# A change to a kernel

A Trainium2 kernel in raw Bass. Each change is traced through the code before it is run; then its result is given, and at the end why.

## The inputs

From the reference program:

~~~python
D_MODEL = 1024
BATCH = 1
SEQ = 512
DEPTH = 1
GRID_W = 64
CTX_LEN = 256
FF_HALF = 2816
F_GROUPS = 4
F_GROUP_DIM = 128
F_WIDTH = F_GROUPS * F_GROUP_DIM
M_HEADS = 4
M_HEAD_DIM = 256
M_WIDTH = M_HEADS * M_HEAD_DIM
CONV_K = 3
CHUNK = 128
N_ADA = 9
EPS = 1e-6
COL_F = 0
COL_Q = COL_F + F_WIDTH
COL_K = COL_Q + M_WIDTH
COL_V = COL_K + M_WIDTH
COL_O = COL_V + M_WIDTH
COL_GATES = COL_O + M_WIDTH
COL_BR = COL_GATES + 4 * M_HEADS
IN_WIDTH = COL_BR + 2 * D_MODEL
DN_HEADS = 8
DN_HEAD_DIM = 128
DN_DIM = DN_HEADS * DN_HEAD_DIM
DN_CHUNK = 64
CONV_WIDTH = 4
SGU_GROUPS = 8
SGU_GROUP_DIM = 128
SGU_DIM = SGU_GROUPS * SGU_GROUP_DIM
SGU_CHUNK = 128
N_GROUPS = 4
EXPERTS_PER_GROUP = 4
N_EXPERTS = N_GROUPS * EXPERTS_PER_GROUP
TOP_K_IN_GROUP = 2
EXPERT_FF = 256
DEEPNORM_ALPHA = (2.0 * DEPTH) ** 0.25
DEEPNORM_BETA = (8.0 * DEPTH) ** -0.25
LN_EPS = 1e-5
NORM_EPS = 1e-6
PROJ_SIZES = (3 * DN_DIM, DN_DIM, DN_HEADS, DN_HEADS, 2 * SGU_DIM, D_MODEL, D_MODEL)
def setup_inputs(seed=0):
    out = dict(first_inputs(seed))
    for name, value in second_inputs(seed + 1).items():
        if name != "x":
            out[name + "_2"] = value
    return out
def setup_inputs(seed=0):
    import zlib
    import numpy as np
    out = dict(_drawn_inputs(seed))
    spreads = {}
    factors = {'conv_b': 36.957,
     'head_g': 2.782,
     'sgu_ln_g_2': 5.486,
     'sgu_ln_b_2': 30.532,
     'router_group_b_2': 6.702,
     'router_expert_b_2': 29.398,
     'ln2_b_2': 2.851,
     'dn_norm_g_2': 2.803,
     'spatial_b_2': 2.76}
    for name, (base, spread) in spreads.items():
        noise = np.random.default_rng([zlib.crc32(name.encode()), seed]).standard_normal(out[name].shape)
        drawn = base * np.exp(spread * noise) if base else spread * noise
        out[name] = __import__('jax').numpy.asarray(drawn.astype(out[name].dtype))
    for name, factor in factors.items():
        out[name] = (out[name] * factor).astype(out[name].dtype)
    return out
~~~

## The kernel

This version passes the check below. Parts that the changes do not touch are left out, as marked.

~~~python
import numpy as np
import concourse.bass as bass
from concourse import mybir
F32 = mybir.dt.float32
F32R = mybir.dt.float32r
ALU = mybir.AluOpType
ACT = mybir.ActivationFunctionType
ds = bass.ds
P = 128
D = 1024
KT = D // P
T = 512
TC = 256
W = T + TC
FFH = 2816
HTILES = FFH // P // 2
ADA = 9
MH = 4
DH = 256
# ... lines 20 to 24 left out
EPS = 1e-6
LN_EPS = 1e-5
# ... lines 27 to 31 left out
RING_RAW, RING_W = 6, 6
ALPHA = 2.0 ** 0.25
# ... lines 34 to 39 left out
TMP = CONST + 4608
MAIN = TMP + 5 * W * 4 + 1024
# ... lines 42 to 46 left out
PARAM_AT = {}
_at = 0
for _n, _s in PARAM_SIZES:
    PARAM_AT[_n] = _at
# ... lines 51 to 58 left out
START = {}
# ... lines 60 to 66 left out
class Stage:
    def __init__(self, e, name):
        self.e, self.nc, self.name, self.used = e, e.nc, name, []
    def sem(self, name):
        s = self.nc.alloc_semaphore(f"{self.name}_{name}")
        self.used.append(s)
        return s
    def sb(self, name, shape, offset, dt=F32):
        size = int(np.prod(shape[1:])) * 4
        assert offset + size <= LIMIT, (self.name, name, offset + size - LIMIT)
        return self.nc.alloc_sbuf_tensor_at(f"{self.name}_{name}", shape, dt, offset=offset)
    def close(self):
        for s in self.used:
            self.nc.gpsimd.sem_clear(s)
        for s in self.e.cleared:
            self.nc.release_semaphore(s)
        self.e.cleared = self.used
def slots(eng, a, b, body, straight=False):
    at = 0
    for name, n, _ in STREAM:
# ... lines 87 to 103 left out
    sp, e.loaded_upto = (e.loaded_upto, min(upto + 2, NSLOTS)), max(e.loaded_upto, min(upto + 2, NSLOTS))
# ... lines 105 to 114 left out
def feed_pool(e, pool, span):
# ... lines 116 to 144 left out
        at = (n * kt + k) * P
# ... lines 146 to 157 left out
        bank = e.bank[2 * p + t // 2] if t < NCH else e.bank[4 + p]
# ... lines 159 to 166 left out
def parts_of(w):
    return [(slice(0, T), 0)] + ([(slice(T, W), 1)] if w == W else [])
NSTRIP = 4
SLOT = 2 * P
EARLY = 9
PER_STEP = 3
class Conditioning:
    def __init__(self, e):
        self.e, self.st = e, Stage(e, "cond")
        self.SC = self.st.sb("sc", [P, KT, 32], MAIN + 141312)
        self.PS = self.st.sb("ps", [P, 2], MAIN + 142336)
        self.ring = [self.st.sb(f"ring{r}", [P, KT * SLOT], MAIN + r * 8192) for r in range(PER_STEP)]
        self.part = [self.st.sb(f"part{r}", [P, SLOT], TMP + 4 * W * 4 + r * SLOT * 4) for r in range(4)]
        self.landed = [self.st.sem(f"landed{r}") for r in range(PER_STEP)]
        self.used, self.parted, self.turned, self.mixed, self.chain = (
            self.st.sem(n) for n in ("used", "parted", "turned", "mixed", "chain"))
        self.steps = (ADA * D // SLOT - EARLY) // PER_STEP
        assert EARLY + PER_STEP * self.steps == ADA * D // SLOT
    def product(self, out, w):
        for k in range(KT):
            q = 32 * (k % NSTRIP)
            last = self.e.nc.tensor.matmul(out[q:q + 32, :], self.SC[:, k, :], w[:, k * SLOT:(k + 1) * SLOT],
                                           start=k < NSTRIP, stop=k >= KT - NSTRIP)
        return last
    def turn(self, out, part):
        for t in range(2):
            last = self.e.nc.tensor.matmul(out[:, 2 * t:2 * t + 2], part[:, t * P:(t + 1) * P], self.PS[:, :],
                                           start=True, stop=True)
        return last
    def shift(self, n0, n, src):
        at = PARAM_AT["b_ada"] + 2 * n0
        return self.e.nc.vector.tensor_tensor(
            self.e.mods[:, 2 * n0:2 * (n0 + n), :], src.rearrange("p (m s) -> p m s", s=2),
            self.e.params[:, at:at + 2 * n].unsqueeze(2).to_broadcast([P, 2 * n, 2]), ALU.add)
    def gains(self, before, after):
        e, V = self.e, self.e.nc.vector
# ... lines 203 to 212 left out
    def out(self, r):
        return self.e.bank[6 + r // 2][:, (r % 2) * SLOT:(r % 2 + 1) * SLOT]
    def sp(self, sp, i):
        for r in range(PER_STEP):
            if i > 1:
                sp.wait_ge(self.used, PER_STEP * (i - 2) + r + 1)
            sp.dma_start(self.ring[r][:, :], self.e.dram["w_ada"][EARLY + PER_STEP * (i - 1) + r]
                         ).then_inc(self.landed[r], 16)
    def pe(self, pe, i):
        if i > 1:
            pe.wait_ge(self.parted, PER_STEP * (i - 1))
            for r in range(PER_STEP):
                n = PER_STEP * (i - 2) + r
                last = self.turn(self.e.bank[7][:, SLOT + 4 * r:SLOT + 4 * r + 4], self.part[n % 4])
            last.then_inc(self.turned, 1)
        if i <= self.steps:
            for r in range(PER_STEP):
                pe.wait_ge(self.landed[r], 16 * i)
                if i > 1 and r == PER_STEP - 1:
                    pe.wait_ge(self.mixed, i - 1)
                self.product(self.out(r), self.ring[r]).then_inc(self.used, 1)
    def act(self, act, i):
        if i <= self.steps:
            for r in range(PER_STEP):
                n = PER_STEP * (i - 1) + r
                act.wait_ge(self.used, PER_STEP * i)
                if n >= 4:
                    act.wait_ge(self.turned, (n - 4) // PER_STEP + 1)
                self.e.nc.scalar.activation(self.part[n % 4][:, :], self.out(r), ACT.Copy).then_inc(self.parted, 1)
    def dve(self, dve, i):
        if i > 1:
            dve.wait_ge(self.turned, i - 1)
            self.shift(EARLY + PER_STEP * (i - 2), PER_STEP, self.e.bank[7][:, SLOT:SLOT + 4 * PER_STEP]
                       ).then_inc(self.mixed, 1)
# ... lines 247 to 355 stand in the diff
        if squares:
            self.sq = [st.sb(f"run_sq{r}", [P, w], TMP + r * W * 4) for r in range(2)]
            self.squared = st.sem("run_squared")
        self.acc = st.sb("run_acc", [P, w], TMP + 4 * W * 4)
        self.summed = st.sem("run_summed")
    def dve_start(self, dve):
        self.e.nc.vector.memset(self.acc[:, :], 0.0).then_inc(self.summed, 1)
    def act(self, act, y, i, p, g):
        if self.squares:
            act.wait_ge(self.e.acc_free, g + 1)
            self.e.nc.scalar.activation(self.sq[p][:, :], y, ACT.Square).then_inc(self.squared, 1)
    def dve(self, dve, y, i, p, g):
        if self.squares:
            dve.wait_ge(self.squared, i + 1)
        else:
            dve.wait_ge(self.e.acc_free, g + 1)
        dve.wait_ge(self.summed, i + 1)
        self.e.nc.vector.tensor_tensor(self.acc[:, :], self.acc[:, :], self.sq[p][:, :] if self.squares else y, ALU.add
                                       ).then_inc(self.summed, 1)
class NormFront:
    def __init__(self, e, name, w, y, uh, ul, acc=None, post=None, pre=None, rstd=None, store=None):
        self.e, self.st, self.w, self.y, self.uh, self.ul = e, Stage(e, name), w, y, uh, ul
        self.acc, self.post, self.pre, self.store = acc, post, pre, store
        self.t = [self.st.sb(f"t{r}", [P, w], TMP + r * W * 4) for r in range(2)]
        self.sq = [self.st.sb(f"sq{r}", [P, w], TMP + (2 + r) * W * 4) for r in range(2)]
        self.ring = self.t + self.sq
        self.r = rstd if rstd is not None else self.st.sb("r", [P, w], TMP + 4 * W * 4)
        self.mean_ready, self.std_ready, self.rstd_ready, self.scaled, self.added, self.squared, self.sq_summed, \
            self.normed, self.hi_ready, self.lo_ready, self.stored = (self.st.sem(n) for n in (
                "mean_ready", "std_ready", "rstd_ready", "scaled", "added", "squared", "sq_summed", "normed",
                "hi_ready", "lo_ready", "stored"))
    def sp(self, sp):
        if self.store is not None:
            sp.wait_ge(self.added, KT)
            sp.dma_start(self.store, self.y[:, :, 0:T]).then_inc(self.stored, 16)
            sp.wait_ge(self.stored, 16)
    def pe(self, pe):
# ... lines 393 to 398 left out
        last.then_inc(self.mean_ready, 1)
        if self.pre is not None:
            pe.wait_ge(self.std_ready, 1)
            for k in range(KT):
                pe.wait_ge(self.squared, k + 1)
# ... lines 404 to 407 left out
    def act(self, act):
        nc, e = self.e.nc, self.e
        def root():
            for c, s in parts_of(self.w):
                last = nc.scalar.activation(self.r[:, c], e.bank[6 + s][:, 0:c.stop - c.start], ACT.Sqrt,
                                            bias=e.eps[:, 0:1])
# ... lines 414 to 428 left out
        if self.pre is not None:
            for k in range(KT):
                act.wait_ge(self.normed, k + 1)
                for c, s in parts_of(self.w):
                    last = nc.scalar.activation(self.uh[:, k, c], self.ring[k % 4][:, c], ACT.Identity,
                                                bias=e.mods[:, 3 * self.pre * KT + k, s:s + 1])
                last.then_inc(self.hi_ready, 1)
    def dve(self, dve):
        nc, e, y, t = self.e.nc, self.e, self.y, self.t
        def scale(k, gain, j, done, t):
# ... lines 439 to 446 left out
        if self.post is not None:
# ... lines 448 to 450 left out
            for k in range(KT):
# ... lines 452 to 455 left out
                dve.wait_ge(self.scaled, k + 1)
# ... lines 457 to 463 left out
        if self.pre is not None:
            ring = self.ring
            scale(0, e.gs, self.pre, self.normed, ring)
            for k in range(KT):
                if k + 1 < KT:
                    scale(k + 1, e.gs, self.pre, self.normed, ring)
                dve.wait_ge(self.hi_ready, k + 1)
# ... lines 471 to 474 left out
                last.then_inc(self.lo_ready, 1)
    def lo_of_out(self, dve, k):
        dve.wait_ge(self.hi_ready, k + 1)
        self.e.nc.vector.tensor_tensor(self.ul[:, k, :], self.y[:, k, :], self.uh[:, k, :].bitcast(F32), ALU.subtract
                                       ).then_inc(self.lo_ready, 1)
def tile_at(t, i):
    return t[:, i, :] if isinstance(i, int) else t[:, ds(i, 1), :].rearrange("p a w -> p (a w)")
def ffn(e, name, up, down, w, htiles, uh, ul, y, hid_at, front=None, late_load=None, cond=None):
    st = Stage(e, name)
# ... lines 484 to 488 left out
    silu_ready, hi_ready, lo_ready, loaded = (st.sem(n) for n in ("silu_ready", "hi_ready", "lo_ready", "loaded"))
# ... lines 490 to 493 left out
    with nc.Block() as block:
        @block.sync
        def _(sp):
            if front is not None:
                front.sp(sp)
            fed = sp_span[0]
            if cond is not None:
                for i in range(1, cond.steps + 1):
                    feed_sp(e, sp, (fed, fed + 1))
                    if i == 1:
                        sp.wait_ge(front.normed, KT)
                    fed += 1
                    cond.sp(sp, i)
            feed_sp(e, sp, (fed, sp_span[1]))
            if late_load is not None:
                sp.wait_ge(e.slot_done, START[f"{up}1"][1])
                sp.dma_start(late_load[0][:, :, :], late_load[1]).then_inc(loaded, 16)
# ... lines 511 to 516 stand in the diff
            if front is not None:
                front.pe(pe)
            for half in range(2):
                def up_slot(nm, i, p, g, ih, gh, ready=None):
                    pe_slot_begin(e, pe, g)
                    pe_feature_major(e, p, KT, 2, uh, ul, ctx, ready=ready).then_inc(e.slot_done, 1)
                g0, g1 = START[f"{up}{half}"]
                if front is not None and half == 0:
                    slots(pe, g0, g0 + 1, lambda *s: up_slot(*s, ready=lambda k: pe.wait_ge(front.lo_ready, k + 1)))
                    if cond is not None:
                        for g in range(g0 + 1, g1):
                            slots(pe, g, g + 1, up_slot)
                            if g - g0 <= cond.steps + 1:
                                cond.pe(pe, g - g0)
                    else:
                        slots(pe, g0 + 1, g1, up_slot)
                else:
                    slots(pe, g0, g1, up_slot)
# ... lines 535 to 538 left out
                slots(pe, d0, d0 + 1, lambda *s: down_slot(*s, ready=lambda k: pe.wait_ge(lo_ready, htiles * half + k + 1)))
                slots(pe, d0 + 1, d1, down_slot)
        @block.scalar
        def _(act):
            if front is not None:
                front.act(act)
            for half in range(2):
                def silu_slot(nm, i, p, g, ih, gh):
# ... lines 547 to 554 left out
                    nc.scalar.activation(tile_at(hh, i), v[p][:, :], ACT.Copy).then_inc(hi_ready, 1)
# ... lines 556 to 613 left out
class Product:
    def __init__(self, seg, pe_body, act_body=None, dve_body=None, ready=None, act_start=None, dve_start=None,
                 sp_start=None, sp_end=None, stages=(), straight=False):
        self.straight = straight
        self.seg, self.pe_body, self.act_body, self.dve_body, self.ready = seg, pe_body, act_body, dve_body, ready
        self.act_start, self.dve_start, self.sp_start, self.sp_end, self.stages = (
            act_start, dve_start, sp_start, sp_end, stages)
# ... lines 621 to 655 left out
        def _(sp):
            products_sp(e, sp, runs, sp_span)
            for r in runs:
                if r.sp_end is not None:
                    r.sp_end(sp)
        @block.gpsimd
        def _(pool):
            feed_pool(e, pool, pool_span)
        @block.tensor
        def _(pe):
            products_pe(e, pe, runs)
        @block.scalar
        def _(act):
            products_act(e, act, runs)
        @block.vector
        def _(dve):
            products_dve(e, dve, runs)
    for r in runs:
        for st in r.stages:
            st.close()
def project_1(e, uh, ul, K, Q, V, XF, bias_tok, front, rows):
    st = Stage(e, "proj")
    nc = e.nc
    raw = [st.sb(f"raw{n}", [P, W], TMP + n * W * 4) for n in range(2)]
# ... lines 680 to 682 left out
    GR = rows.GR
# ... lines 684 to 688 left out
    with nc.Block() as block:
        @block.sync
        def _(sp):
            front.sp(sp)
            sp.wait_ge(front.lo_ready, KT)
            sp.dma_start(bias_tok[:, :], e.dram["bias_tok"]).then_inc(bias_in, 16)
            sp.dma_start(e.dram["uh_s"], uh[:, :, 0:T].bitcast(F32)).then_inc(spilled, 16)
            sp.dma_start(e.dram["ul_s"], ul[:, :, 0:T].bitcast(F32)).then_inc(spilled, 16)
            feed_sp(e, sp, sp_span)
            sp.wait_ge(spilled, 32)
        @block.gpsimd
        def _(pool):
            feed_pool(e, pool, pool_span)
        @block.tensor
        def _(pe):
# ... lines 704 to 718 left out
            x0, x1 = START["wxf"]
# ... lines 720 to 723 left out
        def _(act):
# ... lines 725 to 730 left out
            nc.scalar.activation(GR[:, T:W], e.bank[4 + g0 % 2][:, 0:TC], ACT.Identity,
                                 bias=e.params[:, at:at + 1]).then_inc(e.acc_free, 1)
            def features(dst, w, bias_at, conv_at, m0):
                def body(nm, i, p, g, ih, gh):
                    act.wait_ge(e.slot_done, g + 1)
                    for n in range(2):
                        last = nc.scalar.activation(raw[n][:, 0:T], e.bank[2 * p + n][:, :], ACT.Identity,
                                                    bias=column(bias_at, i, n))
# ... lines 739 to 756 left out
        def _(dve):
# ... lines 758 to 802 left out
            x0, x1 = START["wxf"]
# ... lines 804 to 816 left out
class Fourier:
    def __init__(self, e, XF, yh, yl, at, c_at, uh, ul):
        self.e, self.st, self.XF, self.yh, self.yl, self.uh, self.ul = e, Stage(e, "four"), XF, yh, yl, uh, ul
        sb = self.st.sb
# ... lines 821 to 823 left out
        self.const_in, self.ab_psum, self.ab_ready, self.y_psum, self.y_ready, self.hi_ready, self.lo_ready, self.u_in = (
            self.st.sem(n) for n in ("const_in", "ab_psum", "ab_ready", "y_psum", "y_ready", "hi_ready", "lo_ready",
                                     "u_in"))
# ... lines 827 to 857 left out
    def act(self, act):
        nc, e = self.e.nc, self.e
        for n in range(8):
            act.wait_ge(self.ab_psum, n + 1)
            nc.scalar.activation(self.AB[:, n // 4, n % 4, :], e.bank[n % 2][:, :], ACT.Copy).then_inc(self.ab_ready, 1)
        for gc in range(4):
            act.wait_ge(self.y_ready, gc + 1)
            nc.scalar.activation(self.yh[:, gc, :], self.y[gc % 2][:, :], ACT.Copy).then_inc(self.hi_ready, 1)
    def dve(self, dve):
        nc, e = self.e.nc, self.e
        for gc in range(4):
            dve.wait_ge(self.y_psum, gc + 1)
            nc.vector.tensor_copy(self.y[gc % 2][:, :], e.bank[2 + gc % 2][:, :]).then_inc(self.y_ready, 1)
            dve.wait_ge(self.hi_ready, gc + 1)
            nc.vector.tensor_tensor(self.yl[:, gc, :], self.y[gc % 2][:, :], self.yh[:, gc, :].bitcast(F32), ALU.subtract
                                    ).then_inc(self.lo_ready, 1)
STEPS = [[(T + P * j, None) for j in range(NCC)] + [(P * j, j) for j in range(NCH)],
         [(T + P * j, None) for j in reversed(range(NCC))] + [(P * j, j) for j in reversed(range(NCH))]]
class ScanRows:
    def __init__(self, e, GR, LF, B, RM, ZERO, MP, GC, AE):
        self.e, self.st = e, Stage(e, "rows")
        self.GR, self.LF, self.B, self.RM, self.ZERO, self.MP, self.GC, self.AE = GR, LF, B, RM, ZERO, MP, GC, AE
        self.pre_ready, self.abs_ready, self.exp_ready, self.ln_ready, self.rows_ready, self.col_psum, self.col_ready, \
            self.chain = (self.st.sem(n) for n in ("pre_ready", "abs_ready", "exp_ready", "ln_ready", "rows_ready",
                                                   "col_psum", "col_ready", "chain"))
        self.linked = 0
        self.cut = [[(slice(32 * d, 32 * d + MH), slice(c, c + P)) for c, _ in STEPS[d]] for d in range(2)]
# ... lines 885 to 903 left out
    def dve_sums(self, dve):
        nc, R, link = self.e.nc, 36, self.link
        GR, LF, B, RM, ZERO = self.GR, self.LF, self.B, self.RM, self.ZERO
# ... lines 907 to 917 left out
    def dve_step(self, dve, j):
        nc, link, walk = self.e.nc, self.link, self.walk
        GR, LF, B, RM, MP = self.GR, self.LF, self.B, self.RM, self.MP
# ... lines 921 to 931 left out
    def dve_rows(self, dve):
        B, RM = self.B, self.RM
        self.e.nc.vector.scalar_tensor_tensor(B[:, :], B[:, :], -1.0, RM[:, :], ALU.mult, ALU.subtract
                                              ).then_inc(self.rows_ready, 1)
    def pe(self, pe):
        e, R, n = self.e, 36, NCH + NCC
        pe.wait_ge(self.rows_ready, 1)
        for m, (rows, bank, at) in enumerate(((self.LF, 6, 0), (self.B, 6, n * R), (self.GR, 7, 0))):
            for c in range(n):
                last = e.nc.tensor.matmul(e.bank[bank][:, at + c * R:at + (c + 1) * R], rows[0:R, c * P:(c + 1) * P],
                                          e.ident[0:R, 0:R], start=True, stop=True)
        last.then_inc(self.col_psum, 1)
# ... lines 944 to 951 left out
def scan(e, Q, K, V, C, S, HT, RM, LF, GC, AE, DEC, SEL, MASK, tnum_at, four):
    st = Stage(e, "scan")
    nc = e.nc
    NV = DH + 1
    R, NC = 36, NCH + NCC
# ... lines 957 to 969 left out
    sel_in, zeroed, dec_psum, dec_ready, turned, kept, bc_done, w1_done, wm_done, sw_done, kw_done, num_done, inter_done, aged, upd_done,         c_done, t_done, rd_done, h_first, h_scaled, h_again, chain = (
# ... lines 971 to 984 left out
    with nc.Block() as block:
# ... lines 986 to 997 left out
        def _(pe):
            def turn(n):
# ... lines 1000 to 1069 left out
        def _(act):
            def keep(n):
# ... lines 1072 to 1074 left out
                nc.scalar.activation(out, e.bank[2 + n % 4][:, :].rearrange("p (m c) -> p m c", c=P), ACT.Copy,
                                     scale=DH ** -0.5).then_inc(kept, 1)
            def weigh(g):
# ... lines 1078 to 1084 left out
                if upd[g]:
# ... lines 1086 to 1089 left out
                    for h in range(MH):
                        last = nc.scalar.activation(KW[g % 2][:, h, :].rearrange("p (t c) -> p t c", c=P),
                                                    K[:, 2 * h:2 * h + 2, c:c + P], ACT.Copy,
                                                    scale=WM[:, h, end:end + 1])
# ... lines 1094 to 1105 left out
            def settle(g):
# ... lines 1107 to 1109 left out
                for h in range(MH):
                    last = nc.scalar.activation(HT[:, ch, h * DH:(h + 1) * DH], TN[r][:, h, 0:DH], ACT.Copy,
                                                scale=RD[r][:, 1, h:h + 1])
# ... lines 1113 to 1149 left out
        def _(dve):
# ... lines 1151 to 1155 left out
            def shift(g):
# ... lines 1157 to 1222 left out
class TurnGate:
    def __init__(self, e, name, x, heads, rstd, gain, gate, oh, ol, factor=None):
        self.e, self.st, self.heads, self.wide, self.factor = e, Stage(e, name), heads, D // heads, factor
        self.x, self.rstd, self.gain, self.gate, self.oh, self.ol = x, rstd, gain, gate, oh, ol
# ... lines 1227 to 1230 left out
        self.chain, self.ms_ready, self.sd_ready, self.scaled, self.turned, self.v_ready, self.hi_ready, self.lo_ready = (
            self.st.sem(n) for n in ("chain", "ms_ready", "sd_ready", "scaled", "turned", "v_ready", "hi_ready",
                                     "lo_ready"))
# ... lines 1234 to 1280 left out
    def act(self, act, i):
        for n in range(2):
            act.wait_ge(self.v_ready, 2 * i + n + 1)
            self.e.nc.scalar.activation(tile2(self.oh, i, n), self.v[n][:, :], ACT.Copy).then_inc(self.hi_ready, 1)
# ... lines 1285 to 1300 left out
def product_act(e, seg, xh, xl, out, func, bias=None, norm=None, norm_ready=None, **more):
    def pe_body(pe, p, i, ready):
        return pe_feature_major(e, p, KT, 2, xh, xl, False, between=norm and (lambda: norm.pe(pe, i)), ready=ready)
# ... lines 1304 to 1331 left out
def product_gate_split(e, seg, xh, xl, gate, other, yh, yl, ready=None, pe_last=None, act_last=None):
    st = Stage(e, seg + "_s")
# ... lines 1334 to 1336 left out
    v_ready, hi_ready, lo_ready = (st.sem(n) for n in ("v_ready", "hi_ready", "lo_ready"))
# ... lines 1338 to 1363 left out
        return pe_feature_major(e, p, KT, 2, xh, xl, False, ready=ready)
# ... lines 1365 to 1368 left out
    st = Stage(e, seg)
# ... lines 1370 to 1400 left out
        self.e, self.st, self.GR, self.R, self.SEL, self.COL, self.GL = e, Stage(e, "drows"), GR, R, SEL, COL, GL
# ... lines 1402 to 1409 left out
    def sp(self, sp):
        sp.dma_start(self.SEL[:, :], self.e.dram["sel8"]).then_inc(self.sel_in, 16)
# ... lines 1412 to 1474 left out
    st = Stage(e, "proj2")
# ... lines 1476 to 1480 left out
    con_done, tap_done, silu_done, spilled, turned, kept, squared, r2_done, rr_done, chain = (
        st.sem(n) for n in ("con_done", "tap_done", "silu_done", "spilled", "turned", "kept", "squared", "r2_done",
                            "rr_done", "chain"))
# ... lines 1484 to 1678 left out
            def turn(c, m, x):
                wait(pe, "p_ready", step(c, m + 1, x) + 1)
                for n in range(4):
                    last = nc.tensor.transpose(head(e.bank[x], n), head(XT[c % 2][x], n), e.ident[:, :])
                last.then_inc(s["t_psum"], 1)
# ... lines 1684 to 1817 left out
            def turn(c, m, x):
                wait(act, "t_psum", tstep(c, m, x) + 1)
                wait(act, "xy_psum", step(c, m, x) + 1)
                nc.scalar.activation(X[c % 2][x][:, :], e.bank[x][:, :], ACT.Copy).then_inc(s["x_ready"], 1)
# ... lines 1822 to 2008 left out
    st = Stage(e, "sguv")
# ... lines 2010 to 2014 left out
    ln_in, gelu_done, var_ready, std_ready, chain = (st.sem(n) for n in ("ln_in", "gelu_done", "var_ready", "std_ready",
                                                                        "chain"))
# ... lines 2017 to 2021 left out
        def _(sp):
            sp.dma_start(LNP[:, :], e.dram["sgu_ln"]).then_inc(ln_in, 16)
            feed_sp(e, sp, sp_span)
            sp.wait_ge(ln_in, 16)
        @block.gpsimd
        def _(pool):
            feed_pool(e, pool, pool_span)
        @block.tensor
        def _(pe):
            def body(nm, i, p, g, ih, gh):
                pe_slot_begin(e, pe, g)
                pe_token_major(e, p, 256, xh, xl, False).then_inc(e.slot_done, 1)
            def u_body(nm, i, p, g, ih, gh):
                pe_slot_begin(e, pe, g)
                pe_feature_major(e, p, KT, 2, xh, xl, False).then_inc(e.slot_done, 1)
            slots(pe, a, b, body)
            slots(pe, *u_slots, u_body)
# ... lines 2039 to 2081 left out
    def __init__(self, e, VT, UG, WS, SB, gh, gl):
        self.e, self.st = e, Stage(e, "spat")
        self.VT, self.UG, self.WS, self.SB, self.gh, self.gl = VT, UG, WS, SB, gh, gl
        self.wm = self.st.sb("wm", [P, D // P, P], TMP)
        self.msk = self.st.sb("msk", [P, P], TMP + 4096)
        self.t = [self.st.sb(f"t{r}", [P, T], TMP + 4608 + r * T * 4) for r in range(2)]
        self.v = [self.st.sb(f"v{r}", [P, T], TMP + 4608 + (2 + r) * T * 4) for r in range(2)]
        self.ws_in, self.w_ready, self.mixed, self.t_ready, self.v_ready, self.hi_ready, self.lo_ready = (
            self.st.sem(n) for n in ("ws_in", "w_ready", "mixed", "t_ready", "v_ready", "hi_ready", "lo_ready"))
    def sp(self, sp):
        for t, n in ((self.WS, "spatial_w"), (self.SB, "spatial_b")):
            sp.dma_start(t[:, :, :], self.e.dram[n]).then_inc(self.ws_in, 16)
        sp.dma_start(self.msk[:, :], self.e.dram["causal"]).then_inc(self.ws_in, 16)
# ... lines 2095 to 2112 left out
    def act(self, act, i):
        for n in range(2):
            act.wait_ge(self.v_ready, 2 * i + n + 1)
            self.e.nc.scalar.activation(self.gh[:, 2 * i + n, :], self.v[n][:, :], ACT.Copy
                                        ).then_inc(self.hi_ready, 1)
# ... lines 2118 to 2136 left out
class OutRows:
    def __init__(self, e, yh, yl, X, XR, LN1, at):
        self.e, self.st, self.yh, self.yl, self.ready = e, Stage(e, "late"), yh, yl, None
        self.X, self.XR, self.LN1 = X, XR, LN1
        self.a, self.b = START["w_out2"]
        sb = self.st.sb
        self.hi, self.lo = (sb(n, [P, 2, T], TMP + 8192 + m * 4096, F32R) for m, n in enumerate(("xth", "xtl")))
        self.W, self.GW, self.BW = (sb(n, [P, KT, 32], at + m * 1024) for m, n in enumerate(("rw", "gw", "bw")))
# ... lines 2145 to 2156 left out
        at = PARAM_AT["ln1_g"] + 2 * i + n
# ... lines 2158 to 2176 left out
    def act_residual(self, act, n):
        t, half = n // 2, n % 2
        act.wait_ge(self.res_turned, n + 1)
        self.e.nc.scalar.activation(self.X[:, t, half * 512:(half + 1) * 512], self.e.bank[4 + n % 4][:, :], ACT.Copy,
                                    scale=ALPHA).then_inc(self.res_rows, 1)
# ... lines 2182 to 2187 left out
    def pe(self, pe):
        nc, e = self.e.nc, self.e
        def product(p, t, k):
            out = e.bank[2 * p + t // 2][:, (t % 2) * 256:(t % 2 + 1) * 256]
            col, tok = slice(k * 256, (k + 1) * 256), slice(t * P, (t + 1) * P)
            nc.tensor.matmul(out, self.yh[:, k, tok], e.whi[p][:, col], start=k == 0, stop=False)
            nc.tensor.matmul(out, self.yh[:, k, tok], e.wlo[p][:, col], start=False, stop=False)
            return nc.tensor.matmul(out, self.yl[:, k, tok], e.whi[p][:, col], start=False, stop=k == KT - 1)
        def turn(i):
# ... lines 2197 to 2335 left out
class Grouping:
    def __init__(self, e, late, tok, dest, gsel):
        self.e, self.st, self.late = e, Stage(e, "route"), late
# ... lines 2339 to 2361 left out
    def sp(self, sp):
        d = self.e.dram
        sp.dma_start(self.PRI[:, :], d["priority"]).then_inc(self.const_in, 16)
        sp.dma_start(self.BASE0[:, :], d["group_base"]).then_inc(self.const_in, 16)
        sp.dma_start(self.TRI[:, :], d["before"]).then_inc(self.const_in, 16)
        sp.dma_start(self.tok[:, :, D:REC], d["rec_tail"]).then_inc(self.const_in, 16)
# ... lines 2368 to 2396 left out
        V = nc.vector
# ... lines 2398 to 2466 left out
        V, done = self.e.nc.vector, [0]
# ... lines 2468 to 2477 left out
def moe(e, lead, late):
    nc = e.nc
    st = Stage(e, "moe")
# ... lines 2481 to 2483 left out
    raw = [st.sb(f"raw{r}", [P, 2048], MAIN + 32768 + r * 8192) for r in range(RING_RAW)]
# ... lines 2485 to 2501 left out
    landed = [st.sem(f"landed{r}") for r in range(RING_RAW)]
# ... lines 2503 to 2515 left out
    def lo_ready(eng, s):
        eng.wait_ge(lo_done, s + 1)
    sp_span, pool_span = feed_ahead(e, late.b)
    with nc.Block() as block:
# ... lines 2520 to 2635 left out
        def _(act):
# ... lines 2637 to 2651 left out
            def silu(x):
# ... lines 2653 to 2807 left out
def layout_inputs(i):
    g = {n: np.asarray(v) for n, v in i.items()}
    dram = {}
# ... lines 2811 to 2818 left out
    params = {
# ... lines 2820 to 2853 left out
        dram[n] = layout_stream(m, KT, 2)
# ... lines 2855 to 2902 left out
def setup(nc, dram):
    e = Env()
    e.nc, e.dram, e.cleared = nc, dram, []
    e.split_upto, e.loaded_upto = 2, 2
    at = lambda n, shape, off, dt=F32: nc.alloc_sbuf_tensor_at(n, shape, dt, offset=off)
    e.raw = [at(f"raw{p}", [P, 2048], RAW + p * 8192) for p in range(2)]
    e.whi = [at(f"whi{p}", [P, 2048], WHI + p * 8192, F32R) for p in range(2)]
    e.wlo = [at(f"wlo{p}", [P, 2048], WLO + p * 8192, F32R) for p in range(2)]
    off = [CONST]
    def resident(n, shape):
        t = at(n, shape, off[0])
        off[0] += (int(np.prod(shape[1:])) * 4 + 31) // 32 * 32
        assert off[0] <= TMP, (n, off[0] - TMP)
        return t
    e.params, e.mods = resident("params", [P, NPARAM]), resident("mods", [P, ADA * KT, 2])
    e.gs, e.gg = resident("gs", [P, 3, KT, 2]), resident("gg", [P, 3, KT, 2])
    e.ident, e.ones, e.mean_ones = (resident(n, [P, P]) for n in ("ident", "ones", "mean_ones"))
    e.one_col, e.eps = resident("one_col", [P, 1]), resident("eps", [P, 2])
    e.bank = [nc.alloc_psum_tensor(f"bank{b}", [P, 512], F32) for b in range(8)]
    e.w_landed = [nc.alloc_semaphore(f"w_landed{p}") for p in range(2)]
    e.w_hi, e.w_split, e.slot_done, e.acc_free = (
        nc.alloc_semaphore(n) for n in ("w_hi", "w_split", "slot_done", "acc_free"))
# ... lines 2925 to 2934 stand in the diff
              cond=e.cond)
    at = lambda n, shape, off, dt=F32: nc.alloc_sbuf_tensor_at(n, shape, dt, offset=MAIN + off)
    uh, ul = at("uh_m", [P, KT, W], 24576, F32R), at("ul_m", [P, KT, W], 49152, F32R)
    n2 = NormFront(e, "n2", W, y, uh, ul, acc=acc, post=(0, xr), pre=1, store=dram["h1"])
    K, V, Q = at("K", [P, KT, W], 74752), at("V", [P, NCH + NCC, D + MH], 99328), at("Q", [P, KT, T], 124032)
    XF, bias_tok, GR = at("XF", [P, NCH, 512], 0), at("bias_tok", [P, D + 512], 8192), at("GR", [P, W], 14336)
    B, LF = at("B", [36, W], 20480), nc.alloc_sbuf_tensor_at("LF", [36, W], F32, offset=TMP + 4 * W * 4)
    RM, ZERO = at("RM", [36, W], 17408), nc.alloc_sbuf_tensor_at("ZERO", [36, P], F32, offset=TMP + 5 * W * 4)
    GC, DEC, MP = at("GC", [P, (NCH + NCC) * 36], 140416), at("DEC", [P, 2, 24], 141280), at("MP", [36, 8], 141504)
    AE = at("AE", [P, 2 * (NCH + NCC) * 36], 11264)
    rows = ScanRows(e, GR, LF, B, RM, ZERO, MP, GC, AE)
    project_1(e, uh, ul, K, Q, V, XF, bias_tok, n2, rows)
    SEL, MASK = at("SEL", [36, MH * P], 8192), at("MASK", [P, 2 * P], 10240)
    C = [at(f"C{n}", [P, 2, DH + 1], 24576 + n * 2080) for n in range(2 * MH)]
    S, HT = at("S", [P, NCH, MH, P], 41216), at("HT", [P, NCH, D], 58368)
    uh, ul = at("uh_r", [P, KT, T], 24576, F32R), at("ul_r", [P, KT, T], 40960, F32R)
    yfh, yfl = at("yfh", [P, 4, T], 107520, F32R), at("yfl", [P, 4, T], 115712, F32R)
    four = Fourier(e, XF, yfh, yfl, MAIN + 74752, MAIN + 20480, uh, ul)
    scan(e, Q, K, V, C, S, HT, RM, LF, GC, AE, DEC, SEL, MASK, MAIN + 49408, four)
# ... lines 2954 to 2958 left out
    norm = TurnGate(e, "hn", HT, MH, RS, lambda i, n: column_of(e, PARAM_AT["head_g"], i, n), O, mh, ml)
    mixed, mixed_ready = product_gate_split(e, "w_mproj", mh, ml, GM, GF, yh, yl,
                                            ready=lambda pe, k: pe.wait_ge(norm.lo_ready, k + 1))
    out, acc = product_out(e, "w_out", yh, yl, Y1, XR, dram["h1"], START["w_four"][1], True, mixed_ready)
    products(e, [product_act(e, "wo", uh, ul, O, ACT.Sigmoid, "bo", act_start=norm.act_norm, dve_start=norm.dve_norm),
                 product_act(e, "wgf", uh, ul, GF, ACT.Sigmoid, "bgf", norm=norm, norm_ready=START["wo"][1],
                             straight=True),
                 product_act(e, "wgm", uh, ul, GM, ACT.Sigmoid, "bgm"),
                 product_gate(e, "w_four", 4, yfh, yfl, GF), mixed, out])
    uh, ul = at("uh_b", [P, KT, T], 0, F32R), at("ul_b", [P, KT, T], 16384, F32R)
    n3 = NormFront(e, "n3", T, Y1, uh, ul, acc=acc, post=(1, XR), pre=2)
    Y2 = at("Y2", [P, KT, T], 107520)
    acc = ffn(e, "fb", "gu_b", "dn_b", T, HTILES, uh, ul, Y2, MAIN + 32768, front=n3)
# ... lines 2972 to 2974 left out
    VT, KT_ = at("VTD", [P, NCH, DNH, P], 65536), at("KTD", [P, NCH, DNH, P], 81920)
# ... lines 2976 to 2978 left out
    COL, GL = at("COL", [P, NCH, 4, DNH], 125952), at("GL", [P, DNH, NCH], 126464)
# ... lines 2980 to 2989 left out
    back_in = [back.sem(f"in{k}") for k in range(4)]
    def reload(sp):
        for k in range(4):
            kk = slice(2 * k, 2 * k + 2)
# ... lines 2994 to 3006 left out
    VT, LNP = at("VT", [P, NCH, D], 114688), at("LNP", [P, 2 * D], 65536)
    UG = at("UG", [P, KT, T], 32768)
    sgu_project(e, xh, xl, VT, LNP, UG)
    WS, SB = at("WS", [P, D // P, P], 73728), at("SB", [P, D // P, P], 77824)
# ... lines 3011 to 3026 left out
    dram = {n[:-5]: nc.dram_tensor(n, a.shape, F32, kind="ExternalInput").ap() for n, a in arrays.items()}
    for n, shape in INTERNAL:
        dram[n] = nc.dram_tensor(f"{n}_scratch", shape, F32, kind="Internal").ap()
# ... lines 3030 to 3033 left out
~~~

## The check

Each version is built for the chip and then run in the instruction-level simulator with its race detector on. The run must end, and the outputs must be finite and agree with the reference within bounds. A version can fail by a data race, a semaphore race, a deadlock, NaN or inf, wrong values, a read of memory that it has not written, or a refusal by the build. The simulator fills memory that was never written with NaN and refuses most reads of bytes that still belong to an earlier tile. The race detector takes semaphore waits and drains, with what follows from them, as order. Queue order serves between TensorE's matmuls and transposes, except in the row-tile case below; on another engine it does not order a compute instruction's write after an earlier compute instruction's read, whatever the distance. It also counts as data races, when nothing orders them, two engines on one PSUM bank and 32-partition quadrant, reads included; two matmuls from different row tiles of one tiling mode into one bank and quadrant; and two Pool instructions in which different Q7 cores both read or both write the same 16 partitions, the cores being counted from each operand's start partition. A wait on an engine's compute instruction covers its earlier compute instructions. Most reads of SBUF or PSUM bytes last written under another tensor's name are refused, padding included.

## Change 1, to the kernel above

~~~diff
--- before.py
+++ after.py
@@ -247,109 +247,142 @@
         if i > self.steps:
             dve.wait_ge(self.mixed, self.steps)
             self.gains((1, 2), (0, 1, 2)).then_inc(self.chain, 1)
-def prologue(e):
-    st = Stage(e, "ada")
-    nc = e.nc
-    e.cond = cond = Conditioning(e)
-    ring = [st.sb(f"w{r}", [P, KT * SLOT], MAIN + 24576 + r * 8192) for r in range(EARLY)]
-    part = [st.sb(f"part{r}", [P, SLOT], MAIN + 98304 + r * SLOT * 4) for r in range(EARLY)]
-    x = st.sb("x", [P, KT, W], MAIN)
-    landed = [st.sem(f"landed{r}") for r in range(EARLY)]
-    params_in, x_in, used, parted, turned, silu, ones_set, consts_set, chain = (
-        st.sem(n) for n in ("params_in", "x_in", "used", "parted", "turned", "silu", "ones_set", "consts_set", "chain"))
-    out = [e.bank[r // 2][:, (r % 2) * SLOT:(r % 2 + 1) * SLOT] for r in range(EARLY)]
-    e.x0 = x
-    e.rstd0, act_stats, dve_stats, pe_stats = rms_stats(e, st, W, x)
-    with nc.Block() as block:
-        @block.sync
-        def _(sp):
-            sp.dma_start(e.params[:, :], e.dram["params"]).then_inc(params_in, 16)
-            sp.dma_start(e.ident[:, :], e.dram["ident"]).then_inc(params_in, 16)
-            sp.dma_start(cond.PS[:, :], e.dram["strip_sel"]).then_inc(params_in, 16)
-            sp.dma_start(x[:, :, :], e.dram["x"]).then_inc(x_in, 16)
-            for r in range(EARLY):
-                sp.dma_start(ring[r][:, :], e.dram["w_ada"][r]).then_inc(landed[r], 16)
-            for g in range(2):
-                sp.dma_start(e.raw[g][:, :], e.dram["gu_a0"][g]).then_inc(e.w_landed[g], 16)
-            sp.wait_ge(params_in, 48)
-        @block.gpsimd
-        def _(pool):
-            pool.wait_ge(ones_set, 1)
-            feed_pool(e, pool, (0, 2))
-        @block.scalar
-        def _(act):
-            act.wait_ge(params_in, 48)
-            act.wait_ge(consts_set, 1)
-            for s, n in enumerate(("c", "c_ctx")):
-                at = PARAM_AT[n]
-                nc.scalar.activation(cond.SC[:, :, s], e.params[:, at:at + KT], ACT.Silu).then_inc(silu, 1)
-            act.wait_ge(x_in, 16)
-            act_stats(act)
-            for r in range(EARLY):
-                act.wait_ge(used, min(r | 1, EARLY - 1) + 1)
-                nc.scalar.activation(part[r][:, :], out[r], ACT.Copy).then_inc(parted, 1)
-        @block.tensor
-        def _(pe):
-            pe.wait_ge(silu, 2)
-            pe.wait_ge(params_in, 48)
-            for r in range(EARLY):
-                if r == EARLY // 2:
-                    pe_stats(pe)
-                pe.wait_ge(landed[r], 16)
-                cond.product(out[r], ring[r]).then_inc(used, 1)
-            for r in range(EARLY):
-                pe.wait_ge(parted, r + 1)
-                last = cond.turn(e.bank[5][:, 4 * r:4 * r + 4], part[r])
-            last.then_inc(turned, 1)
-        @block.vector
-        def _(dve):
-            nc.vector.memset(e.one_col[:, :], 1.0).then_inc(ones_set, 1)
-            nc.vector.memset(e.eps[:, 0:1], EPS)
-            nc.vector.memset(e.eps[:, 1:2], LN_EPS)
-            nc.vector.memset(e.mean_ones[:, :], 1.0 / D)
-            nc.vector.memset(cond.SC[:, :, :], 0.0)
-            nc.vector.memset(e.ones[:, :], 1.0).then_inc(consts_set, 1)
-            dve_stats(dve)
-            dve.wait_ge(turned, 1)
-            cond.shift(0, EARLY, e.bank[5][:, 0:4 * EARLY]).then_inc(chain, 1)
-            dve.wait_ge(chain, 1)
-            cond.gains((0,), ())
-    st.close()
-def rms_stats(e, st, w, x):
-    nc = e.nc
-    sq = [st.sb(f"sq{r}", [P, w], TMP + r * W * 4) for r in range(2)]
-    acc = st.sb("acc", [P, w], TMP + 2 * W * 4)
-    rstd = st.sb("rstd", [P, w], TMP + 4 * W * 4)
-    squared, summed, mean_ready, std_ready, rstd_ready = (
-        st.sem(n) for n in ("squared", "summed", "mean_ready", "std_ready", "rstd_ready"))
-    def act_part(act):
+class FirstNorm:
+    def __init__(self, e, uh, ul):
+        self.e, self.uh, self.ul = e, uh, ul
+        e.cond = Conditioning(e)
+        self.st = st = Stage(e, "n1")
+        self.ada = [st.sb(f"ada{r}", [P, KT * SLOT], MAIN + 24576 + r * 8192) for r in range(EARLY)]
+        self.part = [st.sb(f"part{r}", [P, SLOT], MAIN + 98304 + r * SLOT * 4) for r in range(EARLY)]
+        self.x = st.sb("x", [P, KT, W], MAIN)
+        self.sq = [st.sb(f"sq{r}", [P, W], TMP + r * W * 4) for r in range(2)]
+        self.acc, self.rstd = st.sb("acc", [P, W], TMP + 2 * W * 4), st.sb("rstd", [P, W], TMP + 4 * W * 4)
+        self.t = [st.sb(f"t{r}", [P, W], TMP + r * W * 4) for r in range(4)]
+        self.landed = [st.sem(f"landed{r}") for r in range(EARLY)]
+        self.x_in = [st.sem(f"x_in{h}") for h in range(2)]
+        (self.params_in, self.used, self.parted, self.turned, self.silu, self.consts_set, self.chain, self.squared,
+         self.summed, self.mean_ready, self.std_ready, self.rstd_ready, self.scaled, self.gains_set, self.normed,
+         self.hi_ready, self.lo_ready) = (st.sem(n) for n in (
+             "params_in", "used", "parted", "turned", "silu", "consts_set", "chain", "squared", "summed", "mean_ready",
+             "std_ready", "rstd_ready", "scaled", "gains_set", "normed", "hi_ready", "lo_ready"))
+        self.out = [e.bank[r // 2][:, (r % 2) * SLOT:(r % 2 + 1) * SLOT] for r in range(EARLY)]
+        assert EARLY * SLOT == (2 * KT + 2) * P
+    def sp(self, sp):
+        e = self.e
+        sp.dma_start(e.params[:, :], e.dram["params"]).then_inc(self.params_in, 16)
+        sp.dma_start(e.ident[:, :], e.dram["ident"]).then_inc(self.params_in, 16)
+        sp.dma_start(e.cond.PS[:, :], e.dram["strip_sel"]).then_inc(self.params_in, 16)
+        for h in range(2):
+            kk = slice(h * KT // 2, (h + 1) * KT // 2)
+            sp.dma_start(self.x[:, kk, :], e.dram["x"][:, kk, :]).then_inc(self.x_in[h], 16)
+        for r in range(EARLY):
+            if r == EARLY - 1:
+                sp.dma_start(e.raw[0][:, :], e.dram["gu_a0"][0]).then_inc(e.w_landed[0], 16)
+            sp.dma_start(self.ada[r][:, :], e.dram["w_ada"][r]).then_inc(self.landed[r], 16)
+        sp.dma_start(e.raw[1][:, :], e.dram["gu_a0"][1]).then_inc(e.w_landed[1], 16)
+    def pe(self, pe):
+        nc, e = self.e.nc, self.e
+        def turn(out, r0, r1):
+            pe.wait_ge(self.parted, r1)
+            for r in range(r0, r1):
+                last = e.cond.turn(out[:, 4 * (r - r0):4 * (r - r0) + 4], self.part[r])
+            return last
+        pe.wait_ge(self.silu, 2)
+        pe.wait_ge(self.params_in, 48)
+        for r in range(EARLY):
+            pe.wait_ge(self.landed[r], 16)
+            e.cond.product(self.out[r], self.ada[r]).then_inc(self.used, 1)
+            if r == 0:
+                pe.wait_ge(self.summed, KT)
+                for c, s in parts_of(W):
+                    last = nc.tensor.matmul(e.bank[6 + s][:, 0:c.stop - c.start], e.mean_ones[:, :], self.acc[:, c],
+                                            start=True, stop=True)
+                last.then_inc(self.mean_ready, 1)
+            if r in (3, 5, 7):
+                turn(e.bank[5][:, 4 * (r - 3):4 * (r - 1)], r - 3, r - 1)
+            if r == 7:
+                turn(e.bank[5][:, 24:32], 6, 8).then_inc(self.turned, 1)
+        turn(e.bank[7][:, 0:4], 8, 9).then_inc(self.turned, 1)
+    def act(self, act):
+        nc, e = self.e.nc, self.e
+        def parts(r0, r1):
+            act.wait_ge(self.used, r1)
+            for r in range(r0, r1):
+                nc.scalar.activation(self.part[r][:, :], self.out[r], ACT.Copy).then_inc(self.parted, 1)
+        def high(p):
+            act.wait_ge(e.w_landed[p], 16)
+            nc.scalar.activation(e.whi[p][:, :], e.raw[p][:, :], ACT.Copy).then_inc(e.w_hi, 1)
+        act.wait_ge(self.params_in, 48)
+        act.wait_ge(self.consts_set, 1)
+        for s, n in enumerate(("c", "c_ctx")):
+            at = PARAM_AT[n]
+            nc.scalar.activation(e.cond.SC[:, :, s], e.params[:, at:at + KT], ACT.Silu).then_inc(self.silu, 1)
         for k in range(KT):
+            act.wait_ge(self.x_in[2 * k // KT], 16)
             if k >= 2:
-                act.wait_ge(summed, k - 1)
-            nc.scalar.activation(sq[k % 2][:, :], x[:, k, :], ACT.Square).then_inc(squared, 1)
-        act.wait_ge(mean_ready, 1)
-        for c, s in parts_of(w):
-            last = nc.scalar.activation(acc[:, c], e.bank[6 + s][:, 0:c.stop - c.start], ACT.Sqrt,
+                act.wait_ge(self.summed, k - 1)
+            nc.scalar.activation(self.sq[k % 2][:, :], self.x[:, k, :], ACT.Square).then_inc(self.squared, 1)
+        act.wait_ge(self.mean_ready, 1)
+        for c, s in parts_of(W):
+            last = nc.scalar.activation(self.acc[:, c], e.bank[6 + s][:, 0:c.stop - c.start], ACT.Sqrt,
                                         bias=e.eps[:, 0:1])
-        last.then_inc(std_ready, 1)
-    def dve_part(dve):
+        last.then_inc(self.std_ready, 1)
+        for r in range(0, 8, 2):
+            parts(r, r + 2)
+        high(0)
+        act.wait_ge(self.gains_set, 1)
         for k in range(KT):
-            dve.wait_ge(squared, k + 1)
+            act.wait_ge(self.scaled, k + 1)
+            if k >= 4:
+                act.wait_ge(self.lo_ready, k - 3)
+            for c, s in parts_of(W):
+                last = nc.scalar.activation(self.t[k % 4][:, c], self.x[:, k, c], ACT.Identity,
+                                            scale=e.gs[:, 0, k, s:s + 1], bias=e.mods[:, k, s:s + 1])
+            last.then_inc(self.normed, 1)
+            act.wait_ge(self.normed, k + 1)
+            nc.scalar.activation(self.uh[:, k, :], self.t[k % 4][:, :], ACT.Copy).then_inc(self.hi_ready, 1)
             if k == 0:
-                nc.vector.tensor_copy(acc[:, :], sq[0][:, :]).then_inc(summed, 1)
+                parts(8, 9)
+        high(1)
+    def dve(self, dve):
+        nc, e = self.e.nc, self.e
+        V = nc.vector
+        def low(p):
+            dve.wait_ge(e.w_hi, p + 1)
+            V.tensor_tensor(e.wlo[p][:, :], e.raw[p][:, :], e.whi[p][:, :].bitcast(F32), ALU.subtract
+                            ).then_inc(e.w_split, 1)
+        V.memset(e.one_col[:, :], 1.0)
+        V.memset(e.eps[:, 0:1], EPS)
+        V.memset(e.eps[:, 1:2], LN_EPS)
+        V.memset(e.mean_ones[:, :], 1.0 / D)
+        V.memset(e.cond.SC[:, :, :], 0.0)
+        V.memset(e.ones[:, :], 1.0).then_inc(self.consts_set, 1)
+        for k in range(KT):
+            dve.wait_ge(self.squared, k + 1)
+            if k == 0:
+                V.tensor_copy(self.acc[:, :], self.sq[0][:, :]).then_inc(self.summed, 1)
             else:
-                dve.wait_ge(summed, k)
-                nc.vector.tensor_tensor(acc[:, :], acc[:, :], sq[k % 2][:, :], ALU.add).then_inc(summed, 1)
-        dve.wait_ge(std_ready, 1)
-        nc.vector.reciprocal(rstd[:, :], acc[:, :]).then_inc(rstd_ready, 1)
-        dve.wait_ge(rstd_ready, 1)
-    def pe_part(pe):
-        pe.wait_ge(summed, KT)
-        for c, s in parts_of(w):
-            last = nc.tensor.matmul(e.bank[6 + s][:, 0:c.stop - c.start], e.mean_ones[:, :], acc[:, c],
-                                    start=True, stop=True)
-        last.then_inc(mean_ready, 1)
-    return rstd, act_part, dve_part, pe_part
+                dve.wait_ge(self.summed, k)
+                V.tensor_tensor(self.acc[:, :], self.acc[:, :], self.sq[k % 2][:, :], ALU.add).then_inc(self.summed, 1)
+        dve.wait_ge(self.std_ready, 1)
+        V.reciprocal(self.rstd[:, :], self.acc[:, :]).then_inc(self.rstd_ready, 1)
+        dve.wait_ge(self.rstd_ready, 1)
+        for k in range(KT):
+            V.tensor_tensor(self.x[:, k, :], self.x[:, k, :], self.rstd[:, :], ALU.mult).then_inc(self.scaled, 1)
+        dve.wait_ge(self.turned, 1)
+        e.cond.shift(0, 8, e.bank[5][:, 0:32]).then_inc(self.chain, 1)
+        dve.wait_ge(self.chain, 1)
+        e.cond.gains((0,), ()).then_inc(self.gains_set, 1)
+        low(0)
+        for k in range(KT):
+            dve.wait_ge(self.hi_ready, k + 1)
+            V.tensor_tensor(self.ul[:, k, :], self.t[k % 4][:, :], self.uh[:, k, :].bitcast(F32), ALU.subtract
+                            ).then_inc(self.lo_ready, 1)
+            if k == 2:
+                dve.wait_ge(self.turned, 2)
+                e.cond.shift(8, 1, e.bank[7][:, 0:4]).then_inc(self.chain, 1)
+                dve.wait_ge(self.chain, 2)
+        low(1)
 class RunningSum:
     def __init__(self, e, st, w, squares):
         self.e, self.squares = e, squares
@@ -511,6 +544,7 @@
                 sp.wait_ge(loaded, 16)
         @block.gpsimd
         def _(pool):
+            pool.wait_ge(e.w_split, 2)
             feed_pool(e, pool, pool_span)
         @block.tensor
         def _(pe):
@@ -2925,10 +2959,9 @@
     return e
 def program(nc, dram):
     e = setup(nc, dram)
-    prologue(e)
     uh = nc.alloc_sbuf_tensor_at("uh_a", [P, KT, W], F32R, offset=MAIN + 24576)
     ul = nc.alloc_sbuf_tensor_at("ul_a", [P, KT, W], F32R, offset=MAIN + 49152)
-    n1 = NormFront(e, "n1", W, e.x0, uh, ul, pre=0, rstd=e.rstd0)
+    n1 = FirstNorm(e, uh, ul)
     y = nc.alloc_sbuf_tensor_at("y_a", [P, KT, W], F32, offset=MAIN)
     xr = nc.alloc_sbuf_tensor_at("xr", [P, KT, W], F32, offset=MAIN + 24576)
     acc = ffn(e, "fa", "gu_a", "dn_a", W, HTILES, uh, ul, y, MAIN + 73728, front=n1, late_load=(xr, dram["x"]),
~~~

### Trace

1. The hunks in order.
 - Hunk 1 deletes `prologue` and `rms_stats`. It adds `FirstNorm`: tiles `ada` (9 x 8192 B at MAIN+24576), `part` (MAIN+98304), `x` (MAIN), and `sq`, `acc`, `rstd`, `t` in TMP. It uses banks 0 to 4 (products), 5 and 7 (turns), 6 and 7 (statistics), 28 semaphores, and the first two weight splits on ACT and DVE.
 - Hunk 2 puts `pool.wait_ge(e.w_split, 2)` before `feed_pool` in `ffn`.
 - Hunk 3 drops the `prologue(e)` call and builds `n1 = FirstNorm(e, uh, ul)`.

2. Loads. `x` arrives in halves k 0..3 and 4..7, and `self.x_in[2 * k // KT]` gives 0 for k=0..3 and 1 for k=4..7. Each half has its own semaphore, so the Trainium skill's DMA page (a full 16 means that all data landed) is met. `params_in` is waited at its total, 48. The DVE reads `params` in `shift` with no wait of its own. It waits on `turned`, though, and PE reached that after `pe.wait_ge(self.params_in, 48)`.

3. Statistics. ACT k=2 waits `summed` 1, so DVE has finished with `sq[0]`; k=7 waits 6, the read of index 5, which shares slot 1. The DVE chain waits `summed` k for each add. PE waits `summed` 8, which also covers the earlier memset of `mean_ones`. ACT overwrites `acc` with the root after `mean_ready`, so after PE's read. DVE inverts after `std_ready`, waits `rstd_ready`, then multiplies `x` in place; all eight squares were seen through `squared` 8, so ACT is not still reading `x`.

4. Can PE's added waits form a cycle?
 - PE runs product 0, waits `summed` 8 (needs only ACT squares and DVE), then products 1 to 3.
 - At r=3, `turn` waits `parted` 2. ACT gives that after `used` 2, already reached. At r=5 `parted` 4 needs `used` 4; at r=7 `parted` 6 needs 6, then `parted` 8 needs `used` 8, and product 7 has been issued.
 - Product 8 follows, then `parted` 9. ACT reaches `parts(8, 9)` inside k=0, after `gains_set` and `scaled` 1. `gains_set` needs `turned` 1, issued by PE at r=7, before product 8.
 - DVE at k=2 waits `turned` 2, which needs only ACT's k=0. ACT k=4 waits `lo_ready` 1 and k=7 waits 4; DVE gives both from `hi_ready` 1 and 4. The graph is acyclic.

5. The splits. `high(0)` waits `w_landed[0]`; that DMA precedes the last `ada` load. `low(0)` waits `w_hi` 1, which ACT gives before it waits on `gains_set`. `high(1)` ends ACT's part and `low(1)` ends DVE's. PE's slot 0 needs split 0 and slot 1 needs split 1, and neither split waits for a slot. `split_upto, loaded_upto = 2, 2` leaves the pool at slot 2. The body of `feed_pool` is left out, so its exact counts cannot be read here; one increment per slot is what `feed_pool(e, pool, (0, 2))` followed by span 2 onward suggests.

6. Semaphore race on `w_split` or `w_hi`? DVE makes `w_split` 1 and 2; Pool's first increment comes after `pool.wait_ge(e.w_split, 2)`. For `w_hi`, ACT's two increments precede `low(1)`, hence that same wait. No two incrementers run unordered. The same wait follows the `one_col` memset in DVE order, so the removed `ones_set` wait is replaced.

7. PSUM.
 - Products fill bank r//2 halves. `parts(0, 2)` reads bank 0 after `used` 2, when both halves are done; `parts(6, 8)` reads bank 3 after 8; `parts(8, 9)` reads bank 4 after 9.
 - Bank 5 receives columns 0:8, 8:16, 16:24 and 24:32 at r=3, 5, 7, 7. DVE reads 0:32 only after `turned` 1, and the ninth turn goes to bank 7, so no PE write meets that read.
 - Bank 7 columns 0:4 are written after `parted` 9, long after ACT's root read of bank 7.
 - A later `start=True` in a shared bank clears bits and not data, as the Trainium skill's PSUM page states; each earlier group in the same bank and 32-partition quadrant is already complete.

8. Suspicion: does `cond.pe` at i=1 write bank 7 columns 0:256 while DVE reads 0:4? For i=1 there is no `mixed` wait. PE first ran slot g0, whose `ready` takes `lo_ready` up to 8. DVE's `lo_ready` 4 comes after `dve.wait_ge(self.chain, 2)`, which follows that shift. Ordered.

9. Suspicion: slot 0's context accumulator is bank 4 (`4 + p`), read by `parts(8, 9)` after `hi_ready` 1. Could PE start slot 0 too early? `front.pe` ends with a turn that waits `parted` 9, so ACT's read of bank 4 is finished. Banks 0 to 3 were read before that, and bank 5 was read before `gains_set`.

10. SBUF aliases.
 - `uh` (MAIN+24576..49152) covers `ada` 0 to 2 and `ul` covers 3 to 5. ACT writes `uh` after waiting `used` 8; DVE writes `ul` after `turned` 1, which follows product 7.
 - `ada` 6 to 8 and `part` lie under the hidden tiles. Those are written from slot results, and PE issues slots after the products and turns; ACT's wait on a slot covers PE's earlier instructions.
 - `t[0]` and `t[1]` lie over `sq`, `t[2]` over `acc`. ACT's first `t` write follows `gains_set`, after every sum, PE's read and the reciprocal.
 - `t[0]` is rewritten at k=4 after `lo_ready` 1; that also covers ACT's own earlier read of it, through `hi_ready` 1.
 - `cond.ring` overlays `x`; SP waits `normed` 8, after ACT's last `x` read.
 - `cond.part` overlays `rstd`; ACT saw `scaled` 8 first.

11. Values. Old `pre=0` gave `bias=e.mods[:, 3 * self.pre * KT + k]`, and the new bias is `e.mods[:, k, ...]`. `shift(0, 8, ...)` writes mods 0..15, the two vectors of eight tiles. The ninth chunk writes mods 16 and 17, disjoint from ACT's reads. The root and inverse are the same, and x*rstd*gs+shift is the same product. `scale` and `bias` as [P, 1] SBUF operands are legal on ScalarE, and `ACT.Copy` into F32R is the form used for `uh` elsewhere. Does `gains((0,), ())` return an instruction? Its return is in left-out lines; the call with `.then_inc` on `gains((1, 2), (0, 1, 2))` shows that it returns one there, and whether an empty second list changes it cannot be seen.

12. The interface. `ffn` uses `front.sp`, `pe`, `act`, `normed` and `lo_ready`, all defined; its left-out lines presumably use `dve` and `st`, also defined. `n1`'s 28 semaphores replace 23 of the prologue and 11 of the old front, so the count does not grow.

13. Weighing. No cycle, unordered access or wrong index was found in the printed lines. The riskiest new access is the read of bank 7 columns 0:4 in the middle of the split loop, closed by `dve.wait_ge(self.chain, 2)` ahead of `lo_ready` 4. What remains is the left-out counting in `feed_pool` and the return of `gains`. The forecast is a pass.

Verdict before the run: it passes the check (chance of passing: 87 in 100).

### Result

The version passed the check. It also gave the right result on a Trainium2 chip.

## Why change 1 passed

A near version failed with a semaphore race:

~~~text
SemaphoreRace: Pool (I-313) increments semaphore 102:w_hi from 2 to 3 and is not ordered after DVE (I-3259)'s wait for it >= 2, which can be met by Activation (I-2968) (incremented it to 2) and also by this update: on hardware the wait may pass after either.
~~~

From that version to this one:

~~~diff
--- before.py
+++ after.py
@@ -545,4 +545,5 @@
         @block.gpsimd
         def _(pool):
+            pool.wait_ge(e.w_split, 2)
             feed_pool(e, pool, pool_span)
         @block.tensor
~~~

`FirstNorm` takes the first two weight splits away from Pool. ACT's `high(0)` and `high(1)` raise `e.w_hi` to 1 and 2, and DVE's `low(1)` waits for `w_hi` at 2. `feed_pool` in `ffn` raises the same semaphore for later slots.

The rule, from the message, is that a wait must not be one that different unordered increments can meet. The near version lacked `pool.wait_ge(e.w_split, 2)`. There Pool (I-313) moved `w_hi` from 2 to 3 without order after DVE (I-3259)'s wait for at least 2, which Activation (I-2968) meets.

A likely path to Pool's early increment is slot 0: PE needs `lo_ready` up to 8 for it, and `low(1)` comes after those eight. Pool's first later split, whose body is left out, could therefore precede that wait.

With the added line, `w_split` reaches 2 only when the subtraction in `low(1)` completes. That subtraction follows DVE's wait on `w_hi`, so every Pool increment is ordered after it. `w_split` itself has had only DVE's two increments by then. The same line replaces the removed `pool.wait_ge(ones_set, 1)`, since the `one_col` memset is earlier in DVE's order.

The trace in hindsight. The forecast was right. Step 6 decided it: both `w_hi` increments by ACT precede `low(1)`, whose `w_split` increment releases Pool. Step 13 instead ranked the read of bank 7 columns 0:4 as riskiest; that read is ordered as step 8 says, but the near version broke at step 6's place. Step 11's remark that `ACT.Copy` is the form used for `uh` elsewhere goes beyond the printed lines: `NormFront` writes `uh` there with `ACT.Identity`, and `ACT.Copy` is printed for other F32R tiles such as `yh`.

Step 5 guessed at the counting in `feed_pool`, step 11 left open what `gains((0,), ())` returns, and step 12 presumed left-out lines of `ffn`; step 10 took the writers of the hidden tiles from left-out lines. The pass settles these doubts for this version. The message confirms that `feed_pool` raises `w_hi`.

To carry over. When the first increments of a shared counting semaphore move to another engine, check that the engine making the later increments waits either until the last consumer of the early values has passed its wait, through something that consumer signals afterwards, or until the increments which that wait counts have been made.
